# Completion semaphores for the residual load in the projection-and-layer-norm phase

A Trainium2 kernel in raw Bass, reviewed for correctness before it was run.

## The reference

~~~python
import math
import jax, jax.numpy as jnp
from jax import lax
import numpy as np
D_MODEL = 1024
BATCH = 1
SEQ = 1024
DEPTH = 2
CHUNK = 64
Q_BLOCK = 128
F32 = jnp.float32
HEAD_DIM = 64
N_HEADS_SB = 8
N_HEADS_FOX = 8
FORGET_BIAS = 3.0
N_HEADS_DSA = 16
DSA_LATENT = 192
DSA_ROPE = 64
DSA_KEY_DIM = DSA_ROPE + DSA_LATENT
DSA_V_HEAD = 64
IDX_HEADS = 16
IDX_DIM = 64
IDX_TOPK = 256
IDX_SCALE = (IDX_HEADS * IDX_DIM) ** -0.5
ROPE_THETA = 500000.0
D_FF = 2816
CONV_WIDTH = 3
LN_EPS = 1e-5
ALPHA = (2 * DEPTH) ** 0.25
BETA = (8 * DEPTH) ** -0.25
W_IN_AB = 3 * (N_HEADS_SB + N_HEADS_FOX) * HEAD_DIM + N_HEADS_FOX
W_IN_C = N_HEADS_DSA * DSA_KEY_DIM + DSA_ROPE + DSA_LATENT + IDX_HEADS * IDX_DIM + IDX_DIM + IDX_HEADS
kernel_name = 'hybrid_stickbreak_fox_dsa_convffn'
def layer_norm(x, g, b):
    xf = x.astype(F32)
    mu = xf.mean(-1, keepdims=True)
    var = jnp.square(xf - mu).mean(-1, keepdims=True)
    y = (xf - mu) * lax.rsqrt(var + LN_EPS)
    return (y * g.astype(F32) + b.astype(F32)).astype(x.dtype)
def partial_rope(x, positions):
    d = x.shape[-1]
    rot = d // 4
    half = rot // 2
    freqs = ROPE_THETA ** (-jnp.arange(half, dtype=F32) / half)
    ang = positions.astype(F32)[..., None] * freqs
    ang = ang.reshape(ang.shape[:2] + (1,) * (x.ndim - 3) + (half,))
    cos, sin = jnp.cos(ang), jnp.sin(ang)
    xf = x.astype(F32)
    x1, x2, rest = xf[..., :half], xf[..., half:rot], xf[..., rot:]
    out = jnp.concatenate([x1 * cos - x2 * sin, x2 * cos + x1 * sin, rest], axis=-1)
    return out.astype(x.dtype)
def to_blocks(a):
    b, s = a.shape[:2]
    return a.reshape((b, s // Q_BLOCK, Q_BLOCK) + a.shape[2:]).swapaxes(0, 1)
def from_blocks(a):
    nb, b = a.shape[:2]
    return a.swapaxes(0, 1).reshape((b, nb * Q_BLOCK) + a.shape[3:])
def stick_breaking_attention(q, k, v):
    s_len, dh = q.shape[1], q.shape[3]
    scale = dh ** -0.5
    kf, vf = k.astype(F32), v.astype(F32)
    key_pos = jnp.arange(s_len)
    def block(args):
        i, qb = args
        qpos = i * Q_BLOCK + jnp.arange(Q_BLOCK)
        mask = key_pos[None, :] < qpos[:, None]
        z = jnp.einsum('bqhd,bshd->bhqs', qb.astype(F32), kf) * scale
        log_stay = jnp.where(mask, jax.nn.log_sigmoid(-z), 0.0)
        after = lax.cumsum(log_stay, axis=3, reverse=True) - log_stay
        w = jnp.where(mask, jnp.exp(jax.nn.log_sigmoid(z) + after), 0.0)
        return jnp.einsum('bhqs,bshd->bqhd', w, vf)
    out = lax.map(block, (jnp.arange(s_len // Q_BLOCK), to_blocks(q)))
    return from_blocks(out).astype(q.dtype)
def forgetting_attention(q, k, v, f_logit):
    s_len, dh = q.shape[1], q.shape[3]
    scale = dh ** -0.5
    kf, vf = k.astype(F32), v.astype(F32)
    cum = jnp.cumsum(jax.nn.log_sigmoid(f_logit.astype(F32)), axis=1)
    cum_k = cum.transpose(0, 2, 1)
    key_pos = jnp.arange(s_len)
    def block(args):
        i, qb, cq = args
        qpos = i * Q_BLOCK + jnp.arange(Q_BLOCK)
        mask = key_pos[None, :] <= qpos[:, None]
        logits = (jnp.einsum('bqhd,bshd->bhqs', qb.astype(F32), kf) * scale
                  + cq.transpose(0, 2, 1)[..., None] - cum_k[:, :, None, :])
        p = jax.nn.softmax(jnp.where(mask, logits, -jnp.inf), axis=-1)
        return jnp.einsum('bhqs,bshd->bqhd', p, vf)
    out = lax.map(block, (jnp.arange(s_len // Q_BLOCK), to_blocks(q), to_blocks(cum)))
    return from_blocks(out).astype(q.dtype)
def dsa_attention(q, k_lat, q_idx, k_idx, w_idx):
    s_len = q.shape[1]
    topk = min(IDX_TOPK, s_len // 4)
    scale = DSA_KEY_DIM ** -0.5
    klf, kif = k_lat.astype(F32), k_idx.astype(F32)
    key_pos = jnp.arange(s_len)
    def block(args):
        i, qb, qib, wb = args
        qpos = i * Q_BLOCK + jnp.arange(Q_BLOCK)
        visible = key_pos[None, :] < (qpos[:, None] // CHUNK + 1) * CHUNK
        idx_logits = jax.nn.relu(jnp.einsum('bqhd,bsd->bqhs', qib.astype(F32), kif))
        score = jnp.einsum('bqh,bqhs->bqs', wb.astype(F32), idx_logits) * IDX_SCALE
        score = jnp.where(visible[None], score, -jnp.inf)
        top_val, top_idx = lax.top_k(score, topk)
        valid = jnp.isfinite(top_val)
        k_sel = jax.vmap(lambda kb, ib: kb[ib])(klf, top_idx)
        logits = jnp.einsum('bqhd,bqkd->bqhk', qb.astype(F32), k_sel) * scale
        p = jax.nn.softmax(jnp.where(valid[:, :, None, :], logits, -jnp.inf), axis=-1)
        return jnp.einsum('bqhk,bqkc->bqhc', p, k_sel[..., DSA_ROPE:])
    out = lax.map(block, (jnp.arange(s_len // Q_BLOCK), to_blocks(q), to_blocks(q_idx), to_blocks(w_idx)))
    return from_blocks(out).astype(q.dtype)
def mixer_sb_fox(x, w_in, b_f, w_o):
    b, s, _ = x.shape
    gw = N_HEADS_SB * HEAD_DIM
    h = x @ w_in
    parts = jnp.split(h, [gw, 2 * gw, 3 * gw, 4 * gw, 5 * gw, 6 * gw], axis=-1)
    qa, ka, va = [p.reshape(b, s, N_HEADS_SB, HEAD_DIM) for p in parts[:3]]
    qb, kb, vb = [p.reshape(b, s, N_HEADS_FOX, HEAD_DIM) for p in parts[3:6]]
    f_logit = parts[6] + b_f
    oa = stick_breaking_attention(qa, ka, va).reshape(b, s, -1)
    ob = forgetting_attention(qb, kb, vb, f_logit).reshape(b, s, -1)
    return jnp.concatenate([oa, ob], axis=-1) @ w_o
def mixer_dsa(x, positions, w_in, w_uv, w_o):
    b, s, _ = x.shape
    h = x @ w_in
    c0 = N_HEADS_DSA * DSA_KEY_DIM
    c1 = c0 + DSA_ROPE
    c2 = c1 + DSA_LATENT
    c3 = c2 + IDX_HEADS * IDX_DIM
    c4 = c3 + IDX_DIM
    q, k_r, c_lat, q_idx, k_idx, w_idx = jnp.split(h, [c0, c1, c2, c3, c4], axis=-1)
    q = partial_rope(q.reshape(b, s, N_HEADS_DSA, DSA_KEY_DIM), positions)
    k_lat = partial_rope(jnp.concatenate([k_r, c_lat], axis=-1), positions)
    q_idx = partial_rope(q_idx.reshape(b, s, IDX_HEADS, IDX_DIM), positions)
    k_idx = partial_rope(k_idx, positions)
    ctx = dsa_attention(q, k_lat, q_idx, k_idx, w_idx)
    o = jnp.einsum('bshc,hcd->bshd', ctx, w_uv).reshape(b, s, -1)
    return o @ w_o
def conv_ffn(x, w_up, conv_w, conv_b, w_down):
    s = x.shape[1]
    gate, up = jnp.split(x @ w_up, 2, axis=-1)
    gp = jnp.pad(gate, ((0, 0), (CONV_WIDTH - 1, 0), (0, 0)))
    conv = conv_b + conv_w[0] * gp[:, 0:s]
    for j in range(1, CONV_WIDTH):
        conv = conv + conv_w[j] * gp[:, j:j + s]
    return (jax.nn.gelu(conv) * up) @ w_down
def setup_inputs(seed: int = 0) -> dict:
    key = jax.random.key(seed)
    ks = jax.random.split(key, 32)
    nrm = lambda k, shape, scale: jax.random.normal(k, shape, F32) * scale
    offsets = jax.random.randint(ks[1], (BATCH, 1), 0, 4096, dtype=jnp.int32)
    positions = (offsets + jnp.arange(SEQ, dtype=jnp.int32)[None, :]).astype(jnp.int32)
    inp = {'x': nrm(ks[0], (BATCH, SEQ, D_MODEL), 1.0), 'positions': positions}
    d_in = D_MODEL ** -0.5
    inp['l0_w_in'] = nrm(ks[2], (D_MODEL, W_IN_AB), d_in)
    inp['l0_b_f'] = FORGET_BIAS + nrm(ks[3], (N_HEADS_FOX,), 0.1)
    inp['l0_w_o'] = nrm(ks[4], (D_MODEL, D_MODEL), d_in * BETA)
    inp['l0_ln1_g'] = 1.0 + nrm(ks[5], (D_MODEL,), 0.02)
    inp['l0_ln1_b'] = nrm(ks[6], (D_MODEL,), 0.02)
    inp['l0_w_up'] = nrm(ks[7], (D_MODEL, 2 * D_FF), d_in)
    inp['l0_conv_w'] = nrm(ks[8], (CONV_WIDTH, D_FF), CONV_WIDTH ** -0.5)
    inp['l0_conv_b'] = nrm(ks[9], (D_FF,), 0.02)
    inp['l0_w_down'] = nrm(ks[10], (D_FF, D_MODEL), D_FF ** -0.5 * BETA)
    inp['l0_ln2_g'] = 1.0 + nrm(ks[11], (D_MODEL,), 0.02)
    inp['l0_ln2_b'] = nrm(ks[12], (D_MODEL,), 0.02)
    inp['l1_w_in'] = nrm(ks[13], (D_MODEL, W_IN_C), d_in)
    inp['l1_w_uv'] = nrm(ks[14], (N_HEADS_DSA, DSA_LATENT, DSA_V_HEAD), DSA_LATENT ** -0.5)
    inp['l1_w_o'] = nrm(ks[15], (N_HEADS_DSA * DSA_V_HEAD, D_MODEL), (N_HEADS_DSA * DSA_V_HEAD) ** -0.5 * BETA)
    inp['l1_ln1_g'] = 1.0 + nrm(ks[16], (D_MODEL,), 0.02)
    inp['l1_ln1_b'] = nrm(ks[17], (D_MODEL,), 0.02)
    inp['l1_w_up'] = nrm(ks[18], (D_MODEL, 2 * D_FF), d_in)
    inp['l1_conv_w'] = nrm(ks[19], (CONV_WIDTH, D_FF), CONV_WIDTH ** -0.5)
    inp['l1_conv_b'] = nrm(ks[20], (D_FF,), 0.02)
    inp['l1_w_down'] = nrm(ks[21], (D_FF, D_MODEL), D_FF ** -0.5 * BETA)
    inp['l1_ln2_g'] = 1.0 + nrm(ks[22], (D_MODEL,), 0.02)
    inp['l1_ln2_b'] = nrm(ks[23], (D_MODEL,), 0.02)
    return inp
def reference(x, positions,
              l0_w_in, l0_b_f, l0_w_o, l0_ln1_g, l0_ln1_b,
              l0_w_up, l0_conv_w, l0_conv_b, l0_w_down, l0_ln2_g, l0_ln2_b,
              l1_w_in, l1_w_uv, l1_w_o, l1_ln1_g, l1_ln1_b,
              l1_w_up, l1_conv_w, l1_conv_b, l1_w_down, l1_ln2_g, l1_ln2_b):
    mixer_params = [(l0_w_in, l0_b_f, l0_w_o), (l1_w_in, l1_w_uv, l1_w_o)]
    norm1 = [(l0_ln1_g, l0_ln1_b), (l1_ln1_g, l1_ln1_b)]
    ffn_params = [(l0_w_up, l0_conv_w, l0_conv_b, l0_w_down), (l1_w_up, l1_conv_w, l1_conv_b, l1_w_down)]
    norm2 = [(l0_ln2_g, l0_ln2_b), (l1_ln2_g, l1_ln2_b)]
    for i in range(DEPTH):
        if i % 2 == 0:
            m = mixer_sb_fox(x, *mixer_params[i])
        else:
            m = mixer_dsa(x, positions, *mixer_params[i])
        x = layer_norm(ALPHA * x + m, *norm1[i])
        x = layer_norm(ALPHA * x + conv_ffn(x, *ffn_params[i]), *norm2[i])
    return x
_drawn_inputs = setup_inputs
def setup_inputs(seed=0):
    import zlib
    import numpy as np
    out = dict(_drawn_inputs(seed))
    spreads = {}
    factors = {'l0_b_f': 64.0,
     'l0_conv_b': 8.0,
     'l0_ln2_g': 2.688,
     'l1_ln1_g': 2.785,
     'l1_ln1_b': 2.782,
     'l1_conv_b': 8.0,
     'l1_ln2_g': 7.971,
     'l1_ln2_b': 8.211}
    for name, (base, spread) in spreads.items():
        noise = np.random.default_rng([zlib.crc32(name.encode()), seed]).standard_normal(out[name].shape)
        drawn = base * np.exp(spread * noise) if base else spread * noise
        out[name] = __import__('jax').numpy.asarray(drawn.astype(out[name].dtype))
    for name, factor in factors.items():
        out[name] = (out[name] * factor).astype(out[name].dtype)
    return out
~~~

## The kernel before

This version failed with a semaphore race:

~~~text
SemaphoreRace: DVE (I-10039) waits for semaphore $172 o0_x_loaded >= 64, which can be met by SP (I-214) (incremented it to 64) and also by SP (I-228) (incremented it to 128): on hardware the wait may pass after either.
~~~

Parts that the change does not touch are left out, as marked.

~~~python
import numpy as np
from contextlib import ExitStack
import concourse.bass as bass
from concourse import mybir
F32 = mybir.dt.float32
BF16 = mybir.dt.bfloat16
I32 = mybir.dt.int32
ALU = mybir.AluOpType
ACT = mybir.ActivationFunctionType
AX = mybir.AxisListType
P = 128
D_MODEL = 1024
SEQ = 1024
DEPTH = 2
KT = D_MODEL // P
TB = SEQ // P
HALF = SEQ // 2
CHUNK = 64
HEAD_DIM = 64
N_SB = 8
N_FOX = 8
N_PAIRS = (N_SB + N_FOX) // 2
N_DSA = 16
LATENT = 192
ROPE = 64
KEY_DIM = ROPE + LATENT
IDX_HEADS = 16
IDX_DIM = 64
TOPK = min(256, SEQ // 4)
IDX_SCALE = float(IDX_HEADS * IDX_DIM) ** -0.5
SB_SCALE = float(HEAD_DIM) ** -0.5
DSA_SCALE = float(KEY_DIM) ** -0.5
THETA = 500000.0
D_FF = 2816
FT = D_FF // P
ALPHA = float((2 * DEPTH) ** 0.25)
LN_EPS = 1e-5
MASKED = -1e30
HIDDEN_SCORE = -1e38
TAKEN_SCORE = -3e38
SLOTS = 4
LATE_BLOCKS = list(range(TB // 2, TB))
EARLY_BLOCKS = list(range(TB // 2))
BLOCKS = LATE_BLOCKS + EARLY_BLOCKS
GROUP = TB // 2
STEPS = 16
TURN_LAG = {"sb": 3, "fox": 4, "latent": 4}
# ... lines 48 to 52 left out
BATCHES = batches_through(STEPS - 1)
# ... lines 54 to 93 left out
def program(nc, t_in, out):
    with ExitStack() as ctx:
        start = (nc.sbuf_base + 63) // 64 * 64
        KB = 1024
# ... lines 98 to 110 left out
        def sem(name):
            layer_sems.append(nc.alloc_semaphore(name))
# ... lines 113 to 138 left out
        res_at = wroom.at
        x_res = wroom("x_res", [P, TB, D_MODEL], F32)
        arena = wroom.at
        ps = ctx.enter_context(nc.psum_tensor("ps", [P, 8, 512], F32))
# ... lines 143 to 285 left out
        tables = nc.dram_tensor("rope_tables", (4, P, SEQ), F32, kind="Internal").ap()
# ... lines 287 to 293 left out
        CONST_STEPS, GATE_STEPS = 14, 10
# ... lines 295 to 674 left out
                    dve.wait_ge(s_oh, 4 * p + group + 1)
                    dve.tensor_tensor(lo, src, hi, ALU.subtract).then_inc(s_ol, 1)
                kind1, p1, t1 = trailing(pair, slot, kind, prev, 1)
                n1 = (query_block(t1) + 1) * P
                if kind == "sb":
                    z = score_z[t % 4][:, 0:n]
                    dve.wait_ge(s_sfree, STEPS * pair + t + 1)
                    wait_if(dve, s_sc, STEPS * pair + t - 1)
                    dve.scalar_tensor_tensor(soft_a[t % 2][:, 0:n], z, -1.0, z, ALU.mult,
                                             ALU.max).then_inc(s_ab, 1)
                    wait_if(dve, turning.made, turning.prob_free(pair, t))
                    dve.tensor_scalar(prob[t % 4][:, 0:n], z, 0.0, None, ALU.max).then_inc(s_r, 1)
                if kind == "fox":
                    dve.wait_ge(s_qk, STEPS * pair + t + 1)
                    dve.tensor_reduce(row_max[:, t % 4:t % 4 + 1], banks(2 * (t % 2))[:, 0:n], AX.X,
                                      ALU.max).then_inc(s_mx, 1)
                    dve.wait_ge(s_mx, STEPS * own + t + 1)
                    dve.tensor_scalar(neg_max[:, t % 4:t % 4 + 1], row_max[:, t % 4:t % 4 + 1], -SB_SCALE, None,
                                      ALU.mult).then_inc(s_nm, 1)
                if kind1 == "fox":
                    dve.wait_ge(s_sfree, STEPS * p1 + t1 + 1)
                    dve.reciprocal(row_inv[:, t1 % 4:t1 % 4 + 1], row_sum[:, t1 % 4:t1 % 4 + 1]).then_inc(s_ri, 1)
                two_back, p2, t2 = trailing(pair, slot, kind, prev, 2)
                n2 = (query_block(t2) + 1) * P
                if two_back == "fox":
                    dve.wait_ge(s_ph, STEPS * (p2 - N_SB // 2) + t2 + 1)
                    dve.scalar_tensor_tensor(parts0[t2 % 4][1][:, 0:n2], prob[t2 % 4][:, 0:n2],
                                             row_inv[:, t2 % 4:t2 % 4 + 1], parts0[t2 % 4][0][:, 0:n2],
                                             ALU.mult, ALU.subtract).then_inc(s_wfox, 1)
                if kind1 == "sb":
                    dve.wait_ge(s_r, STEPS * p1 + t1 + 1)
                    dve.wait_ge(s_ln, STEPS * p1 + t1 + 1)
                    back = slice(n1 - 1, None, -1)
                    dve.tensor_tensor_scan(prob[t1 % 4][:, back], prob[t1 % 4][:, back], soft_a[t1 % 2][:, back],
                                           0.0, ALU.add, ALU.add).then_inc(s_sc, 1)
                if kind and prev:
                    if slot == 0:
                        make_current_qk(dve, 1, pair)
                    elif slot == 1:
                        make_current_v(dve, 0, pair)
                    elif slot == 5:
                        make_current_v(dve, 1, pair)
                if project and slot == 11:
                    make_current_qk(dve, 0, pair + 1)
        def split_qkv_hi(pool, n, pair):
            pool.wait_ge(w_loaded[n], 16 * (feed_qkv.use(n, pair) + 1))
            pool.wait_ge(s_pj, 6 * (pair - 1) + 2 * (n + 1))
            pool.tensor_tensor(w_hi[n][:, :], w_stage[n][:, :], ones[:, 0:1].to_broadcast([P, KT * P]),
                               ALU.mult).then_inc(w_cast[n], 1)
        def split_qkv_lo(pool, n, pair):
            pool.wait_ge(w_cast[n], feed_qkv.use(n, pair) + 1)
            pool.tensor_tensor(w_lo[n][:, :], w_stage[n][:, :], w_hi[n][:, :], ALU.subtract).then_inc(w_split[n], 1)
        def pair_gpsimd_sb(pool, pair):
            for t in range(STEPS):
                n = (query_block(t) + 1) * P
                pool.wait_ge(s_sc, STEPS * pair + t + 1)
                pool.tensor_tensor(prob[t % 4][:, 0:n], score_z[t % 4][:, 0:n], prob[t % 4][:, 0:n],
                                   ALU.subtract).then_inc(s_sub, 1)
                if t == 2:
                    split_qkv_hi(pool, 2, pair + 1)
                elif t == 3:
                    split_qkv_lo(pool, 2, pair + 1)
                elif t in (6, 11):
                    split_qkv_hi(pool, t // 11, pair + 2)
                elif t in (7, 12):
                    split_qkv_lo(pool, t // 12, pair + 2)
        def pick_head(pool, pair, hh):
            if not isinstance(pair, int) or pair > N_SB // 2:
                pool.wait_ge(s_qk, STEPS * (pair - 1) + 8 * (hh + 1))
            pool.tensor_copy(pick_now[:, hh:hh + 1, :],
                             cum_pick[:, bass.ds(2 * (pair - N_SB // 2) + hh, 1), :]).then_inc(s_pick, 1)
        def all_pairs(eng, each):
            first_fox = N_SB // 2
            each(eng, 0, "sb", None, True)
            with eng.Fori(1, first_fox) as pair:
                each(eng, pair, "sb", "sb", True)
            each(eng, first_fox, "fox", "sb", True)
            with eng.Fori(first_fox + 1, N_PAIRS - 1) as pair:
                each(eng, pair, "fox", "fox", True)
            each(eng, N_PAIRS - 1, "fox", "fox", False)
            each(eng, N_PAIRS, None, "fox", False)
        def rotary_angles(dve, t):
            def then(ins, step):
                ins.then_inc(s_tab, 1)
                dve.wait_ge(s_tab, 11 * t + step)
            if t == 0:
                dve.wait_ge(s_pos, 32)
                then(dve.tensor_copy(pos_f[:, :], pos_i[:, :]), 1)
            else:
                then(dve.tensor_copy(tiny[:, 0:1], rope_rows[:, 0:1]), 1)
            then(dve.tensor_scalar(angle[:, :], pos_f[:, :], rope_rows[:, 2 * t:2 * t + 1], None, ALU.mult), 2)
            then(dve.tensor_scalar(turns[:, :], angle[:, :], inv_2pi, magic, ALU.mult, ALU.add), 3)
            then(dve.tensor_scalar(turns[:, :], turns[:, :], -magic, None, ALU.add), 4)
            for n, c in enumerate((pi_a, pi_b, pi_c)):
                then(dve.scalar_tensor_tensor(angle[:, :], turns[:, :], -c, angle[:, :], ALU.mult, ALU.add), 5 + n)
            then(dve.tensor_scalar(angle[:, :], angle[:, :], pi_max, -pi_max, ALU.min, ALU.max), 8)
        def rotary_sines(act, t):
            act.wait_ge(s_tab, 11 * t + 8)
            if t:
                act.wait_ge(s_tabst, 32)
            act.activation(rope_s[:, :], angle[:, :], ACT.Sin).then_inc(s_sin, 1)
            act.activation(rope_c[:, :], angle[:, :], ACT.Sin, scale=0.5).then_inc(s_sin, 1)
        def rotary_finish(dve, t):
            dve.wait_ge(s_sin, 2 * t + 2)
            dve.tensor_tensor(rope_c[:, :], rope_c[:, :], rope_c[:, :], ALU.mult).then_inc(s_tab, 1)
            dve.wait_ge(s_tab, 11 * t + 9)
            dve.tensor_scalar(rope_c[:, :], rope_c[:, :], -2.0, 1.0, ALU.mult, ALU.add).then_inc(s_tab, 1)
            dve.tensor_scalar(rope_s[:, :], rope_s[:, :], rope_rows[:, 2 * t + 1:2 * t + 2], None,
                              ALU.mult).then_inc(s_tab, 1)
        def rotary_store(act, t):
            act.wait_ge(s_tab, 11 * t + 11)
            for c, tab in enumerate((rope_c, rope_s)):
                act.dma_start(tables[2 * t + c], tab[:, :]).then_inc(s_tabst, 16)
        def heads_sync(sp):
            load_rest(sp, feed_qkv)
            load_first(sp, feed_o0)
            sp.wait_ge(s_tabst, 64)
        def heads_gpsimd(pool):
            for n in range(2):
                split_qkv_hi(pool, n, 1)
                split_qkv_lo(pool, n, 1)
            for hh in range(2):
                pick_head(pool, N_SB // 2, hh)
            with pool.Fori(0, N_SB // 2) as pair:
                pair_gpsimd_sb(pool, pair)
            with pool.Fori(N_SB // 2, N_PAIRS - 2) as pair:
                split_qkv_hi(pool, 2, pair + 1)
                split_qkv_lo(pool, 2, pair + 1)
                for n in range(2):
                    split_qkv_hi(pool, n, pair + 2)
                    split_qkv_lo(pool, n, pair + 2)
                    pick_head(pool, pair + 1, n)
            split_qkv_hi(pool, 2, N_PAIRS - 1)
            split_qkv_lo(pool, 2, N_PAIRS - 1)
            for hh in range(2):
                pick_head(pool, N_PAIRS - 1, hh)
            split_first(pool, feed_o0, (3,))
            pool.wait_ge(s_pj, 6 * N_PAIRS)
            split_first(pool, feed_o0, (0, 1, 2))
        def heads_tensor(pe):
            for e in range(6):
                proj_half(pe, e, 0, range(8))
            pe.wait_ge(s_gact, 1)
            pe.wait_ge(s_gdve, GATE_STEPS)
            pe.wait_ge(s_const, CONST_STEPS)
            all_pairs(pe, pair_tensor)
        def heads_scalar(act):
            rotary_sines(act, 0)
            rotary_store(act, 0)
            proj_evac_hi(act, 0, 0)
            proj_evac_hi(act, 1, 0)
            rotary_sines(act, 1)
            act.preload_act_table_set("natural_log_exp_and_others")
            for e in range(2, 6):
                proj_evac_hi(act, e, 0)
            rotary_store(act, 1)
            all_pairs(act, pair_scalar)
        def heads_vector(dve):
            rotary_finish(dve, 0)
            proj_evac_lo(dve, 0, 0)
            proj_evac_lo(dve, 1, 0)
            rotary_angles(dve, 1)
            proj_evac_lo(dve, 2, 0)
            proj_evac_lo(dve, 3, 0)
            for hh in range(2):
                make_current_qk(dve, hh, 0)
            rotary_finish(dve, 1)
            proj_evac_lo(dve, 4, 0)
            proj_evac_lo(dve, 5, 0)
            for hh in range(2):
                make_current_v(dve, hh, 0)
            all_pairs(dve, pair_vector)
        opening = phase(start_sync, start_gpsimd, start_tensor, start_scalar, start_vector)
        heads = phase(heads_sync, heads_gpsimd, heads_tensor, heads_scalar, heads_vector)
        def back_and_norm(tag, feed, tiles, act_hi, act_lo, names, free_at, bank_of, next_feed, early, load_x=None,
                          final=None, after=None, started=None):
            room = Room(free_at)
            ln_stats = room(f"ln_stats_{tag}", [P, TB, 2 * 6], F32)
            g_rows = room(f"g_rows_{tag}", [P, D_MODEL], F32)
            b_rows = room(f"b_rows_{tag}", [P, D_MODEL], F32)
            s_gb, s_x = sem(f"{tag}_gb_loaded"), sem(f"{tag}_x_loaded")
            s_blk, s_acc = sem(f"{tag}_block_done"), sem(f"{tag}_accumulated")
            s_st, s_mv, s_ve, s_sd, s_rs = [sem(f"{tag}_{n}") for n in
                ("stats", "moments", "variance", "deviation", "rstd")]
            s_g, s_b = sem(f"{tag}_scaled"), sem(f"{tag}_shifted")
            s_nt, s_nh, s_nl = sem(f"{tag}_norm_transposed"), sem(f"{tag}_norm_hi"), sem(f"{tag}_norm_lo")
            s_out = sem(f"{tag}_stored")
            tail = tiles - SLOTS
            def block_done(eng, g, j):
                n = g * tiles + tiles - 1
                if j < GROUP - 1:
                    eng.wait_ge(s_blk, (GROUP - 1) * g + j + 1)
                else:
                    eng.wait_ge(w_used[feed.slot(n)], feed.used(n, 0) + 1)
            def turn_banks(i):
                if i < GROUP:
                    return bank_of[i % 2], bank_of[i % 2] + 1
                return (bank_of[0], bank_of[1]) if i % 2 == 0 else (bank_of[2], bank_of[3])
            def turned_views(i):
                lo_bank, hi_bank = turn_banks(i)
                cols = slice(BLOCKS[i] * P, (BLOCKS[i] + 1) * P)
                for h, bank in enumerate((lo_bank, hi_bank)):
                    ks = slice(4 * h, 4 * h + 4)
                    yield xt_hi[:, ks, cols], xt_lo[:, ks, cols], ps[:, bank, :].rearrange("p (k n) -> p k n", k=4)
            def sync_program(sp):
                if started:
                    sp.wait_ge(*started)
                for n in range(SLOTS, 2 * SLOTS):
                    load_piece(sp, feed, n, 0)
                    if load_x is not None:
                        b = BLOCKS[n - SLOTS]
                        sp.dma_start(x_res[:, b, :], load_x[:, b, :]).then_inc(s_x, 16)
                if after:
                    sp.wait_ge(after["hidden_lo"], FT)
                sp.dma_start(g_rows[:, :], names[0]).then_inc(s_gb, 16)
                sp.dma_start(b_rows[:, :], names[1]).then_inc(s_gb, 16)
                for n in range(2 * SLOTS, 2 * tiles):
                    load_piece(sp, feed, n, 0)
                    if load_x is not None and n < 3 * SLOTS:
                        b = BLOCKS[n - SLOTS]
                        sp.dma_start(x_res[:, b, :], load_x[:, b, :]).then_inc(s_x, 16)
                if next_feed is not None:
                    load_first(sp, next_feed)
                if final is not None:
                    for i, b in enumerate(BLOCKS):
                        sp.wait_ge(s_b, i + 1)
                        sp.dma_start(final[b], x_res[:, b, :]).then_inc(s_out, 16)
                    sp.wait_ge(s_out, 16 * TB)
            def gpsimd_program(pool):
                split_rest(pool, feed)
                if next_feed is not None:
                    split_first(pool, next_feed)
            def tensor_program(pe):
                def tile(g, n, js):
                    piece = g * tiles + n
                    if js[0] == 0:
                        pe.wait_ge(w_split[feed.slot(piece)], feed.use(piece, 0) + 1)
                    for j in js:
                        if after and g == 0 and n == 0:
                            if j < 2:
                                pe.wait_ge(after["gate_copied"], FT - 1 + j)
                            else:
                                pe.wait_ge(after["up_read"], FT - 3 + j)
                        if after and g == 0 and j == 0:
                            pe.wait_ge(after["hidden_lo"], n + 1)
                        if g == 1 and n == 0:
                            pe.wait_ge(s_acc, j + 1)
                        mm = row_product(pe, feed, piece, bank_of[j], act_hi, act_lo, BLOCKS[GROUP * g + j], n, tiles)
                        if j == GROUP - 1:
                            mm.then_inc(w_used[feed.slot(piece)], 1)
                        elif n == tiles - 1:
                            mm.then_inc(s_blk, 1)
                def turn(i):
                    pe.wait_ge(s_b, i + 1)
                    if i == 0:
                        pe.wait_ge(s_acc, GROUP + 1)
                    elif i == 2:
                        pe.wait_ge(s_acc, GROUP + 2)
                    elif i == GROUP + 1:
                        pe.wait_ge(s_acc, 2 * GROUP)
                    freed = {1: 1, 2: 0, 3: 2, 4: 4, 5: 0, 6: 5, 7: 6}.get(i, 0)
                    if freed:
                        pe.wait_ge(s_nl, 2 * freed)
                    for k in range(KT):
                        mm = pe.transpose(ps[:, turn_banks(i)[k // 4], k % 4 * P:(k % 4 + 1) * P],
                                          x_res[:, BLOCKS[i], k * P:(k + 1) * P], ident[:, :])
                    mm.then_inc(s_nt, 1)
                if started:
                    pe.wait_ge(*started)
                else:
                    for n in range(SLOTS):
                        tile(0, n, (0, 1))
                for n in range(SLOTS):
                    tile(0, n, (2, 3))
                for n in range(SLOTS, tiles):
                    tile(0, n, range(GROUP))
                for n in range(tail):
                    tile(1, n, range(GROUP))
                for j in range(GROUP):
                    for n in range(tail, tiles):
                        tile(1, n, (j,))
                        if early and n == tail + 1 and j in (1, 2):
                            turn(2 * (j - 1))
                    if early and j in (1, 2):
                        turn(2 * j - 1)
                if not early:
                    return
                def unit(n, h, ks):
                    early(pe, n, h, ks)
                for n in range(4):
                    if n == 0:
                        pe.wait_ge(s_nl, 2 * GROUP)
                    pe.wait_ge(s_acc, GROUP + 1 + bank_of.index(2 * n))
                    unit(n, 1, range(0, 4))
                    if n == 3:
                        turn(GROUP + 2)
                    unit(n, 1, range(4, KT))
                    if n in (1, 2):
                        turn(GROUP + n - 1)
                turn(GROUP + 3)
                pe.wait_ge(s_nl, 2 * TB)
                for n in range(4):
                    unit(n, 0, range(KT))
            def scalar_program(act):
                def deviation(i):
                    cell = ln_rstd[:, BLOCKS[i]:BLOCKS[i] + 1]
                    act.wait_ge(s_ve, i + 1)
                    act.activation(cell, cell, ACT.Sqrt).then_inc(s_sd, 1)
                def highs(i):
                    act.wait_ge(s_nt, i + 1)
                    for hi, _, src in turned_views(i):
                        act.activation(hi, src, ACT.Copy).then_inc(s_nh, 1)
                for i in range(GROUP):
                    deviation(i)
                if not early:
                    for i in range(GROUP, TB):
                        deviation(i)
                    return
                deviation(GROUP)
                highs(0)
                deviation(GROUP + 1)
                highs(1)
                highs(2)
                deviation(GROUP + 2)
                highs(3)
                deviation(GROUP + 3)
                for i in range(GROUP, TB):
                    highs(i)
            def vector_program(dve):
                def accumulate(i):
                    g, j, b = i // GROUP, i % GROUP, BLOCKS[i]
                    block_done(dve, g, j)
                    if load_x is not None:
                        dve.wait_ge(s_x, 16 * (i + 1))
                    dve.scalar_tensor_tensor(x_res[:, b, :], x_res[:, b, :], ALPHA, banks(bank_of[j]), ALU.mult,
                                             ALU.add).then_inc(s_acc, 1)
                    dve.wait_ge(s_acc, i + 1)
                    for h in range(2):
                        dve.bn_stats(ln_stats[:, b, 6 * h:6 * h + 6],
                                     x_res[:, b, h * HALF:(h + 1) * HALF]).then_inc(s_st, 1)
                    dve.wait_ge(s_st, 2 * i + 2)
                    dve.bn_aggr(ln_mv[:, b, :], ln_stats[:, b, :]).then_inc(s_mv, 1)
                    dve.wait_ge(s_mv, i + 1)
                    dve.tensor_scalar(ln_rstd[:, b:b + 1], ln_mv[:, b, 1:2], LN_EPS, None, ALU.add).then_inc(s_ve, 1)
                def normalize(i):
                    b = BLOCKS[i]
                    if i == 0:
                        dve.wait_ge(s_gb, 32)
                    dve.scalar_tensor_tensor(x_res[:, b, :], x_res[:, b, :], ln_mv[:, b, 0:1], g_rows[:, :],
                                             ALU.subtract, ALU.mult).then_inc(s_g, 1)
                    dve.wait_ge(s_sd, i + 1)
                    dve.reciprocal(ln_rstd[:, b:b + 1], ln_rstd[:, b:b + 1]).then_inc(s_rs, 1)
                    dve.wait_ge(s_g, i + 1)
                    dve.wait_ge(s_rs, i + 1)
                    dve.scalar_tensor_tensor(x_res[:, b, :], x_res[:, b, :], ln_rstd[:, b:b + 1], b_rows[:, :],
                                             ALU.mult, ALU.add).then_inc(s_b, 1)
                def lows(i):
                    for h, (hi, lo, src) in enumerate(turned_views(i)):
                        dve.wait_ge(s_nh, 2 * i + h + 1)
                        dve.tensor_tensor(lo, src, hi, ALU.subtract).then_inc(s_nl, 1)
                for i in range(GROUP):
                    accumulate(i)
                for i in range(GROUP):
                    normalize(i)
                if not early:
                    for i in range(GROUP, TB):
                        accumulate(i)
                        normalize(i)
                    return
                accumulate(GROUP)
                lows(0)
                accumulate(GROUP + 1)
                lows(1)
                lows(2)
                accumulate(GROUP + 2)
                lows(3)
                normalize(GROUP)
                accumulate(GROUP + 3)
                normalize(GROUP + 1)
                lows(GROUP)
                normalize(GROUP + 2)
                lows(GROUP + 1)
                normalize(GROUP + 3)
                lows(GROUP + 2)
                lows(GROUP + 3)
            return phase(sync_program, gpsimd_program, tensor_program, scalar_program, vector_program)
        hroom = Room(arena)
        hid_hi = hroom("hid_hi", [P, FT, SEQ], BF16)
        hid_lo = hroom("hid_lo", [P, FT, SEQ], BF16)
        after_hid = hroom.at
        def early_strips(feed):
            def unit(pe, n, h, ks):
                if h == 1 and ks[0] == 0:
                    pe.wait_ge(w_split[feed.slot(n)], feed.use(n, 0) + 1)
                mm = product_part(pe, feed, n, h, ks)
                if h == 0 and ks[-1] == KT - 1:
                    mm.then_inc(w_used[feed.slot(n)], 1)
            return unit
        def feed_forward_up(tag, feed, conv_rows, next_feed):
            room = Room(after_hid)
            gate = [room(f"gate{a}_{tag}", [P, SEQ + 2], F32) for a in range(2)]
            conv = [room(f"conv{a}_{tag}", [P, SEQ], F32) for a in range(2)]
            conv_w = sb(f"conv_w_{tag}", [P, FT * 4], F32, 2560)
            assert keep.at <= 2560
            s_cw, s_zero = sem(f"{tag}_conv_w"), sem(f"{tag}_gate_pad")
            s_gt, s_cv, s_ge, s_hm, s_hh, s_hl = [sem(f"{tag}_{n}") for n in
                ("gate_copied", "conv_step", "gelu", "hidden", "hidden_hi", "hidden_lo")]
            def sync_program(sp):
                sp.dma_start(conv_w[:, :], conv_rows).then_inc(s_cw, 16)
                load_rest(sp, feed)
                load_first(sp, next_feed)
            def gpsimd_program(pool):
                for a in range(2):
                    pool.memset(gate[a][:, 0:2], 0.0).then_inc(s_zero, 1)
                split_rest(pool, feed)
                split_first(pool, next_feed)
            def tensor_program(pe):
                with pe.Fori(1, feed.iters) as i:
                    for a in range(2):
                        pe.wait_ge(s_gt, 2 * i - 1 + a)
                        products(pe, feed, 2 * a, i, 4 * a, xt_hi, xt_lo, 0, KT, True, True)
                        pe.wait_ge(s_hm, 2 * i - 1 + a)
                        products(pe, feed, 2 * a + 1, i, 4 * a + 2, xt_hi, xt_lo, 0, KT, True, True)
            def scalar_program(act):
                with act.Fori(0, feed.iters) as i:
                    for a in range(2):
                        act.wait_ge(w_used[2 * a], feed.used(2 * a, i) + 1)
                        act.wait_ge(s_cv, 3 * (2 * i))
                        act.activation(gate[a][:, 2:SEQ + 2], banks(4 * a), ACT.Copy).then_inc(s_gt, 1)
                        act.wait_ge(s_cv, 3 * (2 * i + a + 1))
                        act.activation(conv[a][:, :], conv[a][:, :], ACT.Gelu_apprx_tanh).then_inc(s_ge, 1)
                        act.wait_ge(s_hm, 2 * i + a + 1)
                        act.activation(hid_hi[:, 2 * i + a, :], conv[a][:, :], ACT.Copy).then_inc(s_hh, 1)
            def vector_program(dve):
                dve.wait_ge(s_cw, 16)
                dve.wait_ge(s_zero, 2)
                with dve.Fori(0, feed.iters) as i:
                    for a in range(2):
                        m = 2 * i + a
                        def tap(j):
                            return conv_w[:, bass.ds(4 * m + j, 1)]
                        dve.wait_ge(s_gt, m + 1)
                        dve.wait_ge(s_hl, 2 * i)
                        dve.tensor_scalar(conv[a][:, :], gate[a][:, 0:SEQ], tap(0), tap(3), ALU.mult,
                                          ALU.add).then_inc(s_cv, 1)
                        dve.wait_ge(s_cv, 3 * m + 1)
                        dve.scalar_tensor_tensor(conv[a][:, :], gate[a][:, 1:SEQ + 1], tap(1), conv[a][:, :],
                                                 ALU.mult, ALU.add).then_inc(s_cv, 1)
                        dve.wait_ge(s_cv, 3 * m + 2)
                        dve.scalar_tensor_tensor(conv[a][:, :], gate[a][:, 2:SEQ + 2], tap(2), conv[a][:, :],
                                                 ALU.mult, ALU.add).then_inc(s_cv, 1)
                        dve.wait_ge(s_ge, m + 1)
                        dve.wait_ge(w_used[2 * a + 1], feed.used(2 * a + 1, i) + 1)
                        dve.tensor_tensor(conv[a][:, :], conv[a][:, :], banks(4 * a + 2), ALU.mult).then_inc(s_hm, 1)
                        dve.wait_ge(s_hh, m + 1)
                        dve.tensor_tensor(hid_lo[:, m, :], conv[a][:, :], hid_hi[:, m, :],
                                          ALU.subtract).then_inc(s_hl, 1)
            programs = phase(sync_program, gpsimd_program, tensor_program, scalar_program, vector_program)
            return programs, dict(hidden_lo=s_hl, gate_copied=s_gt, up_read=s_hm)
        def v_blocks(pe, feed, n, cols, bank, blocks):
            slot = feed.slot(n)
            for b in blocks:
                for k in range(KT):
                    for m, (a, w) in enumerate(((xt_hi, w_hi), (xt_lo, w_hi), (xt_hi, w_lo))):
                        mm = pe.matmul(ps[:, bank + b // 4, b % 4 * cols:(b % 4 + 1) * cols],
                                       a[:, k, b * P:(b + 1) * P], w[slot][:, k * cols:(k + 1) * cols],
                                       start=(k == 0 and m == 0), stop=(k == KT - 1 and m == 2))
            return mm
        def early_small(feed):
            def unit(pe, n, h, ks):
                if h == 1 and ks[0] == 0:
                    pe.wait_ge(w_split[feed.slot(n)], feed.use(n, 0) + 1)
                if n < 3:
                    mm = product_part(pe, feed, n, h, ks)
                else:
                    mm = v_blocks(pe, feed, n, P, 6, [4 * h + k // 2 for k in ks if k % 2 == 0])
                if h == 0 and ks[-1] == KT - 1:
                    mm.then_inc(w_used[feed.slot(n)], 1)
            return unit
        up0, up0_sems = feed_forward_up("up0", feed_up0, t_in["l0_conv"], feed_down0)
        run_phases(
            opening, heads,
            back_and_norm("o0", feed_o0, KT, mix_hi, mix_lo, (t_in["l0_ln1_g"], t_in["l0_ln1_b"]),
                          arena + 32 * KB, (0, 2, 4, 6), feed_up0, early_strips(feed_up0), load_x=t_in["x"],
                          started=(s_ol, 4 * N_PAIRS)),
            up0,
            back_and_norm("dn0", feed_down0, FT, hid_hi, hid_lo, (t_in["l0_ln2_g"], t_in["l0_ln2_b"]),
                          after_hid, (0, 4, 2, 6), feed_small, early_small(feed_small), after=up0_sems))
        clear_sems()
        span = [(i + 1) * P for i in range(TB)]
        at_of = [sum(span[:i]) for i in range(TB)]
        picky = [i for i in range(TB) if (i + 1) * P > TOPK]
        sc_at = {i: at_of[i] - at_of[picky[0]] for i in picky}
        room = Room(arena)
        lat_hi, lat_lo = [room(n, [P, 2, SEQ], BF16) for n in ("lat_hi", "lat_lo")]
        val_hi = room("val_hi", [P, TB, LATENT + 64], BF16)
        val_lo = room("val_lo", [P, TB, P], BF16)
        hide = room("hide", [P, sum(span)], BF16)
        score = room("score", [P, sum(span[i] for i in picky)], F32)
        rope_q = [room(n, [ROPE, SEQ], F32) for n in ("rope_q_cos", "rope_q_sin")]
        after_score = room.at
        rope_i = [room(n, [P, SEQ], F32) for n in ("rope_i_cos", "rope_i_sin")]
        w_idx = room("w_idx", [P, TB, IDX_HEADS], F32)
        qi_hi, qi_lo = [room(n, [P, KT, SEQ], BF16) for n in ("qi_hi", "qi_lo")]
        ki_hi = [room(f"ki_hi{h}", [P, SEQ], BF16) for h in range(2)]
        ki_lo = [room(f"ki_lo{h}", [P, SEQ], BF16) for h in range(2)]
        strip_f = room("strip_f", [P, SEQ], F32)
        strip_w = room("strip_w", [P, SEQ], F32)
        relu = [strip_f, strip_w]
        s_tl5 = sem("tables_loaded")
        s_f5, s_c5, s_s5, s_a5, s_h5, s_l5 = [sem(n) for n in
            ("strip_copied", "strip_cos", "strip_sin", "strip_rotated", "strip_hi", "strip_lo")]
        s_v5h, s_v5l, s_w5, s_z5 = sem("val_hi_written"), sem("val_lo_written"), sem("w_idx_written"), sem("zeros_written")
        s_iq, s_ir, s_ia, s_i0 = sem("idx_product"), sem("idx_relu"), sem("idx_added"), sem("score_zeroed")
# ... lines 1189 to 1350 left out
        q_dram = nc.dram_tensor("q_split", (2 * N_DSA, P, 2, SEQ), BF16, kind="Internal").ap()
# ... lines 1352 to 1732 left out
def kernel(**inputs):
# ... lines 1734 to 1779 left out
    for name, v in d.items():
        arrays[f"in_{name}"] = v
        t_in[name] = nc.dram_tensor(f"in_{name}", v.shape, mybir.dt.from_np(v.dtype), kind="ExternalInput").ap()
    out = nc.dram_tensor("out", (TB, P, D_MODEL), F32, kind="ExternalOutput").ap()
# ... lines 1784 to 1787 left out
~~~

## The change

The output-projection phase brings the eight residual row blocks of `x` into `x_res` while its weight pieces stream in, and the accumulate step adds them to the projection. The change gives the two groups of four blocks a completion semaphore each, `s_x[0]` and `s_x[1]`. Every accumulate waits for its whole group, `16 * GROUP`, so no block is released by another block's completion count. The order of the loads and the rest of the phase stay as they were.

~~~diff
--- before.py
+++ after.py
@@ -851,9 +851,10 @@
             room = Room(free_at)
             ln_stats = room(f"ln_stats_{tag}", [P, TB, 2 * 6], F32)
             g_rows = room(f"g_rows_{tag}", [P, D_MODEL], F32)
             b_rows = room(f"b_rows_{tag}", [P, D_MODEL], F32)
-            s_gb, s_x = sem(f"{tag}_gb_loaded"), sem(f"{tag}_x_loaded")
+            s_gb = sem(f"{tag}_gb_loaded")
+            s_x = [sem(f"{tag}_x_loaded{g}") for g in range(2)]
             s_blk, s_acc = sem(f"{tag}_block_done"), sem(f"{tag}_accumulated")
             s_st, s_mv, s_ve, s_sd, s_rs = [sem(f"{tag}_{n}") for n in
                 ("stats", "moments", "variance", "deviation", "rstd")]
             s_g, s_b = sem(f"{tag}_scaled"), sem(f"{tag}_shifted")
@@ -882,18 +883,18 @@
                 for n in range(SLOTS, 2 * SLOTS):
                     load_piece(sp, feed, n, 0)
                     if load_x is not None:
                         b = BLOCKS[n - SLOTS]
-                        sp.dma_start(x_res[:, b, :], load_x[:, b, :]).then_inc(s_x, 16)
+                        sp.dma_start(x_res[:, b, :], load_x[:, b, :]).then_inc(s_x[0], 16)
                 if after:
                     sp.wait_ge(after["hidden_lo"], FT)
                 sp.dma_start(g_rows[:, :], names[0]).then_inc(s_gb, 16)
                 sp.dma_start(b_rows[:, :], names[1]).then_inc(s_gb, 16)
                 for n in range(2 * SLOTS, 2 * tiles):
                     load_piece(sp, feed, n, 0)
                     if load_x is not None and n < 3 * SLOTS:
                         b = BLOCKS[n - SLOTS]
-                        sp.dma_start(x_res[:, b, :], load_x[:, b, :]).then_inc(s_x, 16)
+                        sp.dma_start(x_res[:, b, :], load_x[:, b, :]).then_inc(s_x[1], 16)
                 if next_feed is not None:
                     load_first(sp, next_feed)
                 if final is not None:
                     for i, b in enumerate(BLOCKS):
@@ -1004,9 +1005,9 @@
                 def accumulate(i):
                     g, j, b = i // GROUP, i % GROUP, BLOCKS[i]
                     block_done(dve, g, j)
                     if load_x is not None:
-                        dve.wait_ge(s_x, 16 * (i + 1))
+                        dve.wait_ge(s_x[g], 16 * GROUP)
                     dve.scalar_tensor_tensor(x_res[:, b, :], x_res[:, b, :], ALPHA, banks(bank_of[j]), ALU.mult,
                                              ALU.add).then_inc(s_acc, 1)
                     dve.wait_ge(s_acc, i + 1)
                     for h in range(2):
~~~

## The check

The check is the build for the chip, then a run in the instruction-level simulator with its race detector on. The run must end, and the outputs must be finite and agree with the reference within bounds. The ways it can end:

A. it passes
B. a data race: two accesses to the same memory (SBUF, PSUM or DRAM) that nothing orders, a PSUM bank conflict among them
C. a semaphore race: a wait that different increments can meet, or an increment or clear that is not ordered with a wait and can change what the wait sees
D. deadlock or hang: instructions wait on each other for ever, whether the build finds the cycle, the simulator stops, or the run times out
E. NaN or inf turns up in an output or on the way
F. wrong values: finite, but they differ from the reference by more than the check allows
G. a read of memory that was never written or still holds another tile's data, or an access out of bounds
H. the build refuses the kernel: no space, an operand or instruction that the hardware rules do not allow, or a check of the builder such as low-precision accumulation
I. the chip stops the program with an error

## The review, before the run

**The changed semaphores.**
- The first SP loop, n = 4..7, adds 16 to `s_x[0]` four times. The second, with `n < 3 * SLOTS`, covers n = 8..11 and adds 16 to `s_x[1]` four times.
- The wait is `dve.wait_ge(s_x[g], 16 * GROUP)`, which is 64. That is the whole total of its semaphore, so it passes only when all four DMAs have landed. The Trainium skill's DMA page warns about DMAs in flight that share a count; that case is closed here.
- The blocks match: `BLOCKS[n - SLOTS]` gives indices 0..3 and 4..7, and `g = i // GROUP` splits them the same way.
- For calls without `load_x` the semaphores are never touched. Each call allocates one more. The earlier report names $172, so the 256 limit looks safe, though `clear_sems` is not shown.

**Deadlock.** The first four x loads sit behind `load_piece(4..7)`, which need only the first splits. The second four need the splits of pieces 4..7, which need PE's use of pieces 0..3. Neither depends on `accumulate`. Waiting for the whole group therefore closes no cycle.

**Other counts, safe.**
- `s_gb >= 32` is the full total of two DMAs.
- `s_blk` is `3 * g + j + 1`, matching three increments per group.
- PE's g = 1 products wait `s_acc >= j + 1` before reusing a bank pair.

**PSUM banks in `turn`, for o0 with `bank_of = (0, 2, 4, 6)`.** The earlier failure was raised in `accumulate(3)`, so code after it may not have been judged. `turn_banks(i)` for i < 4 returns `bank_of[i % 2], bank_of[i % 2] + 1`, so turns 0..3 use banks 0-1, 2-3, 0-1, 2-3.
- `turn(0)` waits `s_acc >= 5`. `accumulate(4)` has read banks 0-1, so this is safe.
- `turn(1)` writes banks 2-3. These hold the g = 1, j = 1 product, which `accumulate(5)` reads through `banks(bank_of[1])`. It needs `s_acc >= 6`. Its only waits are `s_b >= 2` and, from `freed = {1: 1, ...}`, `s_nl >= 2`.
- `turn(2)` writes banks 0-1 and waits `s_acc >= 6`. DVE runs `lows(0)` before `accumulate(5)`, so this is safe.
- `turn(3)` writes banks 2-3 after `s_nl >= 4`, so `lows(1)` is done and this is safe.

DVE's order is `accumulate(GROUP)`, `lows(0)`, `accumulate(GROUP + 1)`, `lows(1)`. `s_nl` reaches 2 at the end of `lows(0)`, before `accumulate(5)` starts.

On the other side, `accumulate(5)` waits `s_blk >= 5`, which PE's last j = 1 tile posts immediately before `turn(1)`. After that point nothing orders the two. PE transposes into banks 2 and 3 while DVE reads them as the second operand of `scalar_tensor_tensor`.

The Trainium skill's PSUM page calls two engines on one bank and quadrant a collision. The sum for that block could also be overwritten before it is read.

The waits for i = 1 and i = 2 suit a layout where turn 1 reuses `bank_of[0]` and turn 2 takes `bank_of[1]`. The code shown does not have that layout. dn0, with `bank_of = (0, 4, 2, 6)`, has the same hole on banks 4-5.

**Later turns, safe.**
- `turn(4)` waits `s_nl >= 8`, `turn(5)` waits `s_acc >= 8`, and turns 6 and 7 wait for `lows(4)` and `lows(5)`.
- The early strips wait for `s_nl >= 8` and the matching `s_acc` before the odd banks, and `s_nl >= 16` before the even ones.

**Shapes and numerics.** These are untouched by the change. Reads of `x_res` follow their DMAs.

**Least trusted place:** `turn(1)` against `accumulate(GROUP + 1)` on `bank_of[1]`.

Chances: A 0.10, B 0.77, C 0.05, D 0.02, E 0.01, F 0.03, G 0.01, H 0.01, I 0.00

Forecast: B

## The result

The version failed with a data race.

~~~text
PsumBankConflict: PSUM bank conflict (core 0): DVE READ(ps) and the earlier PE WRITE(ps) both use PSUM bank 2, partitions 0-31, and nothing orders them: the earlier instruction is PE instruction #4748 and engine DVE is only synchronized with PE instructions through #4744. Two engines may not access one 2048-byte PSUM bank within the same 32-partition quadrant at the same time, reads included and whether or not their bytes overlap (here partitions 0-127 on PE and 0-127 on DVE): the bank is one single-ported RAM per partition and the hardware does not arbitrate. On trn2 the NEFF runs to completion and NRT reports TRAINIUM_NC_ERROR_TYPE_PSUM_COLLISION (NRT_EXEC_COMPLETED_WITH_ERR, code 1004), a colliding read can return corrupted data and a colliding Activation or DVE write is mostly dropped; measured for every pairing of a PE write, an Activation read or write and a DVE read or write in one block, clean across quadrants and across banks. Order the two with a semaphore wait, or put them on different banks. (neuron-cc's scheduler fences such pairs, in a pass concourse does not run; Tile serializes the accesses to each PSUM bank.)
Prior Instruction I-4917 :  PE Matmult out=[dt.float32@ps_set+1408:[[4096, 128], [1, 128]]] in=[dt.float32@ident_49_set:[[128, 128], [1, 128]], dt.float32@x_res_76_set+5504:[[8192, 128], [1, 128]]] start_tensor_calc=True stop_tensor_calc=True is_transpose=True tile_size=(128, 128) tile_position=(0, 0) 
Current Instruction I-10088 : DVE TensorScalarPtr wait:S[o0_x_loaded1]>=64 out=[dt.float32@x_res_76_set+1024:[[8192, 128], [1, 1024]]] in=[dt.float32@x_res_76_set+1024:[[8192, 128], [1, 1024]], 1.4142135623730951, dt.float32@ps_set+1024:[[4096, 128], [1, 1024]]] op0=AluOpType.mult reverse0=False op1=AluOpType.add reverse1=False apply_transpose=False is_tensor_scalar_addr=False is_scalar_tensor_tensor=True is_tensor_tensor_scan=False negate_second_output=False  update:S[o0_accumulated]++1
~~~

## The repair

A later version passed the same check. Against the failing version:

~~~diff
--- before.py
+++ after.py
@@ -863,19 +863,20 @@
             tail = tiles - SLOTS
             def block_done(eng, g, j):
                 n = g * tiles + tiles - 1
                 if j < GROUP - 1:
                     eng.wait_ge(s_blk, (GROUP - 1) * g + j + 1)
                 else:
                     eng.wait_ge(w_used[feed.slot(n)], feed.used(n, 0) + 1)
             def turn_banks(i):
                 if i < GROUP:
-                    return bank_of[i % 2], bank_of[i % 2] + 1
+                    bank = bank_of[1 if i == 2 else 0]
+                    return bank, bank + 1
                 return (bank_of[0], bank_of[1]) if i % 2 == 0 else (bank_of[2], bank_of[3])
             def turned_views(i):
                 lo_bank, hi_bank = turn_banks(i)
                 cols = slice(BLOCKS[i] * P, (BLOCKS[i] + 1) * P)
                 for h, bank in enumerate((lo_bank, hi_bank)):
                     ks = slice(4 * h, 4 * h + 4)
                     yield xt_hi[:, ks, cols], xt_lo[:, ks, cols], ps[:, bank, :].rearrange("p (k n) -> p k n", k=4)
             def sync_program(sp):
                 if started:
~~~

## Why

The changed semaphores are not at fault. The fault lies in `turn_banks` combined with the waits in `turn`, both untouched by the change and present in the version before. That earlier run stopped at a wait of 64, which is `16 * (i + 1)` for i = 3, so `accumulate(3)`. It did not report on the code behind it.

**Reading the message.** A row of `ps` is 4096 floats and a bank is 512.
- The PE output at `ps_set+1408` is 2 * 512 + 3 * 128: bank 2, k = 3.
- Its input at `x_res_76_set+5504` is 5 * 1024 + 3 * 128: block 5, k = 3. `BLOCKS` starts 4, 5, so block 5 is i = 1 and the instruction belongs to `turn(1)`.
- The DVE instruction writes `x_res_76_set+1024`, which is block 1, or i = 5. It reads 1024 floats from `ps_set+1024`, banks 2 and 3. It is the first `scalar_tensor_tensor` of `accumulate(5)`, and it carries the new wait `S[o0_x_loaded1]>=64`.

**Events for o0, `bank_of = (0, 2, 4, 6)`, tail = 4.**
1. In the j = 1 round of the second group PE runs tiles 4 and 5, `turn(0)`, tiles 6 and 7, then `turn(1)`.
2. Tile 7 completes the product in banks 2-3 and raises `s_blk` to 5: three from the first group, then j = 0 and j = 1.
3. `accumulate(5)` waits for `3 * 1 + 1 + 1 = 5`, then reads `banks(bank_of[1])`.
4. `turn(1)` waits for `s_b >= 2` and, through `{1: 1, ...}`, for `s_nl >= 2`. DVE reaches `s_nl = 2` at the end of `lows(0)`, which stands before `accumulate(GROUP + 1)` in DVE's code.
5. `return bank_of[i % 2], bank_of[i % 2] + 1` sends `turn(1)` to banks 2-3. Nothing makes these transposes wait for the read, and the latest PE work that the read waits for is the matmul before them.

The instruction numbers fit. If #4744 is that last matmul and waits take no number, the transposes k = 0..3 are #4745 to #4748, and k = 3 is the last to write bank 2.

**The repair.** `bank = bank_of[1 if i == 2 else 0]` gives turns 0 to 3 the first banks 0, 0, 2, 0. The existing waits then match:
- `turn(1)` reuses banks 0-1 after `lows(0)`.
- `turn(2)` takes banks 2-3 after `s_acc >= 6`, when `accumulate(5)` has read them.
- `turn(3)` reuses banks 0-1 after `lows(1)`, at `s_nl >= 4`.

`turned_views` calls the same function, so the ACT and DVE readers follow the move. The line `return bank, bank + 1` only returns the pair. The writer leaves the bank, so this cures the fault rather than hiding it. The printed repair keeps `s_x[0]` and `s_x[1]`, and it passed.

Adding `pe.wait_ge(s_acc, GROUP + 2)` for i = 1 under the old layout should also order the pair (not run).

**Not settled.** In dn0, with `bank_of = (0, 4, 2, 6)`, the old code has the same hole on banks 4-5. The run ended before reporting on it.

## On a chip

By the documents, yes, if the two overlap in time. By the Trainium skill's page "PSUM — Partial Sum Buffer", a PE write and a VectorE read of one bank and quadrant at once are not arbitrated: the run ends with status 1004 and the read mostly returns wrong data. By the code, transposes that land before the read would also replace the block's projection sum without any collision; which of the two a chip would show was not run.

## The review in hindsight

The forecast was right, and the review named the exact pair: `turn(1)` writing banks 2-3 against `accumulate(5)` reading them. The step that decided it was comparing the bank from `turn_banks(1)` with the place of `s_nl = 2` in DVE's order. It found that count before `accumulate(GROUP + 1)`. It also noted that the earlier report stopped at `accumulate(3)`, so later code might be unjudged. Its remark that the waits suit a layout with turn 1 on `bank_of[0]` and turn 2 on `bank_of[1]` is what the repair does.

One real but harmless flaw is in the deadlock paragraph. It states what `load_piece` waits for as if read from code ("which need only the first splits"), while that function lies in lines left out above. The conclusion held in the runs, but it was an assumption there.

## What to carry to other kernels

When a change removes the error that stopped a run, the code after that point may never have been judged; trace it as if it were new. Where a PSUM bank is chosen by one formula and its wait by a separate table, list bank, last reader and awaited count for each trip side by side. The awaited count must be raised at the completion of the last reader of that bank, or of work ordered behind that completion (an increment on a trailing nop is not by itself a completion signal); a count raised earlier in the reader's own program order proves nothing about that read.
